# A change to a kernel

A Trainium2 kernel in raw Bass. Each change is traced through the code before it is run; then its result is given, and at the end why.

## The inputs

From the reference program:

~~~python
D_MODEL = 2048
BATCH = 1
SEQ = 256
DEPTH = 2
MIX_WIDTH = D_MODEL
HEAD_DIM = 128
ATTN_WIDTH = MIX_WIDTH // 2
N_HEADS = ATTN_WIDTH // HEAD_DIM
POOL_WIDTH = MIX_WIDTH - ATTN_WIDTH
POOL_WINDOWS = (2, 4, 8, 16)
N_POOL_GROUPS = len(POOL_WINDOWS)
POOL_GROUP = POOL_WIDTH // N_POOL_GROUPS
IN_WIDTH = 3 * ATTN_WIDTH + POOL_WIDTH
DILATED_CONFIGS = ((128, 1), (512, 4), (2048, 16))
Q_BLOCK = 64
ROPE_DIM = HEAD_DIM // 4
ROPE_THETA = 500000.0
D_FF = 4 * D_MODEL
EPS = 1e-6
NEG_BIG = -1e30
kernel_name = "hybrid_dilated_attn_multiscale_pool_encoder"
_drawn_inputs = setup_inputs
def setup_inputs(seed: int = 0) -> dict:
    key = jax.random.key(seed)
    ks = jax.random.split(key, 16)
    f32 = jnp.float32
    def gain(k, n):
        return 1.0 + 0.05 * jax.random.normal(k, (DEPTH, n), f32)
    x = jax.random.normal(ks[0], (BATCH, SEQ, D_MODEL), f32)
    positions = jnp.broadcast_to(jnp.arange(SEQ, dtype=jnp.int32), (BATCH, SEQ))
    return {
        "x": x,
        "positions": positions,
        "g_mix_pre": gain(ks[1], D_MODEL),
        "w_in": jax.random.normal(ks[2], (DEPTH, D_MODEL, IN_WIDTH), f32) * D_MODEL ** -0.5,
        "g_attn_out": gain(ks[3], ATTN_WIDTH),
        "w_pool": jax.random.normal(ks[4], (DEPTH, N_POOL_GROUPS, POOL_GROUP, POOL_GROUP), f32) * POOL_GROUP ** -0.5,
        "pool_scale": 1.0 + 0.1 * jax.random.normal(ks[5], (DEPTH, POOL_WIDTH), f32),
        "g_pool_out": gain(ks[6], POOL_WIDTH),
        "w_out": jax.random.normal(ks[7], (DEPTH, MIX_WIDTH, D_MODEL), f32) * MIX_WIDTH ** -0.5,
        "g_mix_post": gain(ks[8], D_MODEL),
        "g_ffn_pre": gain(ks[9], D_MODEL),
        "w_up": jax.random.normal(ks[10], (DEPTH, D_MODEL, D_FF), f32) * D_MODEL ** -0.5,
        "w_down": jax.random.normal(ks[11], (DEPTH, D_FF, D_MODEL), f32) * D_FF ** -0.5,
        "g_ffn_post": gain(ks[12], D_MODEL),
    }
def setup_inputs(seed=0):
    import zlib
    import numpy as np
    out = dict(_drawn_inputs(seed))
    spreads = {}
    factors = {}
    for name, (base, spread) in spreads.items():
        noise = np.random.default_rng([zlib.crc32(name.encode()), seed]).standard_normal(out[name].shape)
        drawn = base * np.exp(spread * noise) if base else spread * noise
        out[name] = __import__('jax').numpy.asarray(drawn.astype(out[name].dtype))
    for name, factor in factors.items():
        out[name] = (out[name] * factor).astype(out[name].dtype)
    return out
~~~

## The kernel

This version passes the check below. Parts that the changes do not touch are left out, as marked.

~~~python
import numpy as np
import concourse.bass as bass
from concourse import mybir
F32 = mybir.dt.float32
F32R = mybir.dt.float32r
I32 = mybir.dt.int32
ALU = mybir.AluOpType
ACT = mybir.ActivationFunctionType
AX = mybir.AxisListType
P = 128
D = 2048
SEQ = 256
DEPTH = 2
T = SEQ // P
HALF_W = D // 2
HEADS = HALF_W // 128
WINDOWS = (2, 4, 8, 16)
GROUP = HALF_W // len(WINDOWS)
D_FF = 4 * D
ROPE = 32
THETA = 500000.0
EPS = 1e-6
NEG_BIG = -1e30
CH = 512
KT = D // P
PAIRS = 4
FF_GROUPS = D_FF // D
UNITS_A = 8
CHUNKS = D // CH
HU_B1 = 2 * UNITS_A
HU_B2 = HU_B1 + CHUNKS
HU_F = HU_B2 + CHUNKS
HU_GROUP = 4 * CHUNKS
HU_LAYER = HU_F + FF_GROUPS * HU_GROUP
ACC_B1 = UNITS_A
ACC_B2 = ACC_B1 + CHUNKS
ACC_F = ACC_B2 + CHUNKS
ACC_LAYER = ACC_F + FF_GROUPS * 2 * CHUNKS
TB_Y = 4
TB_QK = 6
TB_H2 = 14
TB_F = 18
TB_LAYER = TB_F + FF_GROUPS * CHUNKS
XG_Y = 8
XG_O = 12
XG_H2 = 16
XG_LAYER = 24
SQ_Y = 8
SQ_B2 = 10
SQ_H2 = 18
SQ_F = 26
SQ_LAYER = 34
RS_X1, RS_P, RS_A, RS_POST1, RS_X2, RS_POST2 = 0, 2, 3, 4, 6, 8
RS_LAYER = 10
COL_X1, COL_P, COL_A, COL_POST1, COL_X2, COL_POST2 = 0, 2, 4, 6, 8, 10
G_MIX, G_FFN, G_ATTN, G_POOL, G_LAYER = 0, 16, 32, 40, 48
Y_ORDER = [(0, 0), (1, 0), (0, 1), (1, 1)]
def mix_order(t, c):
    return 4 * (c // 2) + 2 * t + c % 2
def ff_order(t, c):
    return 2 * c + t
BAND = P + max(WINDOWS) // 2
BAND_AT = SEQ - BAND
RING = 2 * PAIRS
RAW = PAIRS
XG_SLOTS = 2
T_INIT = 2 * CHUNKS
def trunc_bits(v, bits):
    m, e = np.frexp(v)
    return float(np.ldexp(np.trunc(np.ldexp(m, bits)), int(e) - bits))
def build(nc, x_in, positions, g_mix_pre, w_in, g_attn_out, w_pool, pool_scale, g_pool_out,
          w_out, g_mix_post, g_ffn_pre, w_up, w_down, g_ffn_post, out):
    top = [((nc.sbuf_base + 31) // 32) * 32]
    def region(nbytes):
        at = top[0]
        top[0] += (nbytes + 31) // 32 * 32
        assert top[0] <= nc.sbuf_usable_end, top[0]
        return at
    def at(name, shape, dtype, offset):
        return nc.alloc_sbuf_tensor_at(name, shape, dtype, offset=offset)
    def own(name, shape, dtype=F32):
        return at(name, shape, dtype, region(4 * int(np.prod(shape[1:]))))
    x = own("x", [P, T, D])
    raw = own("raw", [P, RAW, 2 * CH])
    w_hi = own("w_hi", [P, RING, 2 * CH], F32R)
    w_lo = own("w_lo", [P, RING, 2 * CH], F32R)
# ... lines 87 to 95 left out
    f_hi = at("f_hi", [P, KT, SEQ], F32R, r_f)
    f_lo = at("f_lo", [P, KT, SEQ], F32R, r_f + 4 * KT * SEQ)
# ... lines 98 to 110 left out
    act_f = at("act_f", [P, T, CH], F32, r_qkv)
    post_row = own("post_row", [P, D])
    r_xg = region(4 * XG_SLOTS * CH)
    xg = at("xg", [P, XG_SLOTS, CH], F32, r_xg)
    rope_tmp = at("rope_tmp", [P, 4, 4, 4, ROPE // 2], F32, r_xg)
    ident = own("ident", [P, P])
    bias = own("bias", [P, T, SEQ])
    band = own("band", [P, len(WINDOWS), T, BAND])
    rows_mix = at("rows_mix", [2 * KT, P], F32, r_f)
    rows_others = at("rows_others", [4 * KT, P], F32, r_f + 4 * P)
    gains_d = own("gains_d", [P, 2, DEPTH + 1, KT])
    gains_half = own("gains_half", [P, 2, DEPTH + 1, KT // 2])
    gain = own("gain", [P, G_LAYER])
    cos_t = own("cos_t", [P, T, ROPE // 2])
    sin_t = own("sin_t", [P, T, ROPE // 2])
    pos_i = own("pos_i", [P, T], I32)
    ss_x = own("ss_x", [P, T, CHUNKS])
    ss_post = own("ss_post", [P, T, CHUNKS])
    ss_p = own("ss_p", [P, T])
    mean_sq = own("mean_sq", [P, 12])
    rstd = own("rstd", [P, 12])
    neg_max = own("neg_max", [P, HEADS, T])
    den = own("den", [P, HEADS, T])
    rden = own("rden", [P, HEADS, T])
    minus_half = own("minus_half", [P, 2])
    ones = own("ones", [P, 1])
    warm = own("warm", [P, 1])
    rt = [own(f"rt{n}", [P, T, ROPE // 2]) for n in range(6)]
    rt_i = own("rt_i", [P, T, ROPE // 2], I32)
    pos_f = own("pos_f", [P, T])
    freq = own("freq", [P, ROPE // 2])
    acc_bank = [nc.alloc_psum_tensor(f"acc_bank{t}", [P, CH], F32) for t in range(T)]
    t_bank = [nc.alloc_psum_tensor(f"t_bank{n}", [P, CH], F32) for n in range(2)]
    s_bank = [nc.alloc_psum_tensor(f"s_bank{n}", [P, CH], F32) for n in range(2)]
    o_bank = nc.alloc_psum_tensor("o_bank", [P, CH], F32)
    ssa_bank = nc.alloc_psum_tensor("ssa_bank", [P, CH], F32)
    sem = nc.alloc_semaphore
    gains_loaded, others_loaded, pos_loaded = (sem("gains_loaded"), sem("others_loaded"),
                                               sem("pos_loaded"))
    ones_made, warm_done = sem("ones_made"), sem("warm_done")
    x_loaded = [sem(f"x_loaded{n}") for n in range(3)]
    raw_loaded = [sem(f"raw_loaded{p}") for p in range(RAW)]
    pool_w_loaded, scale_loaded = sem("pool_w_loaded"), sem("scale_loaded")
    post_row_loaded = sem("post_row_loaded")
    stored = sem("stored")
    hi_made, lo_made, w_used = sem("hi_made"), sem("lo_made"), sem("w_used")
    acc_done = sem("acc_done")
    acc_free = [sem(f"acc_free{t}") for t in range(T)]
# ... lines 159 to 162 left out
    sq_done, mean_ready, rstd_ready = sem("sq_done"), sem("mean_ready"), sem("rstd_ready")
    post_ready = sem("post_ready")
    f_ready, fhi_made, flo_made = sem("f_ready"), sem("fhi_made"), sem("flo_made")
    setup_done, gains_turned, gains_ready, gain_ready = (sem("setup_done"), sem("gains_turned"),
                                                         sem("gains_ready"), sem("gain_ready"))
    ident_made, table_step, band_ready, bias_ready = (sem("ident_made"), sem("table_step"),
                                                      sem("band_ready"), sem("bias_ready"))
    angle_ready, rope_table_ready = sem("angle_ready"), sem("rope_table_ready")
    pooled_done, pooled_ready, y_done, y_ready = (sem("pooled_done"), sem("pooled_ready"),
                                                  sem("y_done"), sem("y_ready"))
    rope_step = sem("rope_step")
    s_done, score_ready, max_ready = sem("s_done"), sem("score_ready"), sem("max_ready")
    exp_done, rden_ready, prob_ready = sem("exp_done"), sem("rden_ready"), sem("prob_ready")
    o_done, o_squared, o_summed = sem("o_done"), sem("o_squared"), sem("o_summed")
    ssa_done = sem("ssa_done")
    def h_cols(t):
        return slice(t * P, (t + 1) * P)
    def c_cols(c):
        return slice(c * CH, (c + 1) * CH)
    ld = bass.ds
    def f_out(dst, u, t):
        return dst[:, ld(u * 4, 4), h_cols(t)]
    def result_stands(eng, t, result, hu):
        if t == 0:
            eng.wait_ge(acc_done, result + 1)
        else:
            eng.wait_ge(w_used, RING + PAIRS * hu + PAIRS)
    with nc.Block() as block:
        @block.sync
        def _(sp):
            sp.dma_start(rows_mix[:, :], g_mix_pre.rearrange("l (k p) -> (l k) p", p=P)
                         ).then_inc(gains_loaded, 16)
            x_rows = x_in[0].rearrange("(t p) d -> t p d", p=P)
            sp.dma_start(x[:, 0, 0:D // 2], x_rows[0][:, 0:D // 2]).then_inc(x_loaded[0], 16)
            def load_half(w, l, row, col, hu):
                for p in range(PAIRS):
                    sp.wait_ge(lo_made, hu * PAIRS + p + 1)
                    src = w[ld(l, 1), ld(row + p * 2 * P, 2 * P), ld(col, CH)]
                    sp.dma_start(raw[:, p, :].rearrange("p (k c) -> p k c", k=2),
                                 src.rearrange("a (k p) c -> p (a k) c", p=P)
                                 ).then_inc(raw_loaded[p], 16)
            def load_unit(w, l, row, col, hu):
                load_half(w, l, row, col, hu)
                load_half(w, l, row + HALF_W, col, hu + 1)
            def load_post_row(g, l):
                src = g[ld(l, 1), :].to_broadcast([P, D])
                sp.dma_start(post_row[:, :], src).then_inc(post_row_loaded, 16)
            def load_group(l, g):
                hu = l * HU_LAYER + HU_F + g * HU_GROUP
                with sp.Fori(0, CHUNKS) as u:
                    load_unit(w_up, l, 0, g * D + u * CH, hu + u * 2)
                with sp.Fori(0, CHUNKS) as c:
                    load_unit(w_down, l, g * D, c * CH, hu + 2 * CHUNKS + c * 2)
            with sp.Fori(0, DEPTH) as l:
                hu = l * HU_LAYER
                with sp.Fori(0, 2) as u:
                    load_unit(w_in, l, 0, 3 * HALF_W + u * CH, hu + u * 2)
                sp.wait_ge(acc_done, l * ACC_LAYER + 1)
                sp.dma_start(w_pool_s[:, :, :],
                             w_pool[ld(l, 1)].rearrange("a g (c p) d -> p (a g c) d", p=P)
                             ).then_inc(pool_w_loaded, 16)
                sp.dma_start(scale_row[:, :], pool_scale[ld(l, 1), :].to_broadcast([P, HALF_W])
                             ).then_inc(scale_loaded, 16)
                with sp.Fori(0, 6) as u:
                    load_unit(w_in, l, 0, u * CH, hu + 4 + u * 2)
                sp.wait_ge(post_ready, T_INIT + l * 4 * CHUNKS)
                load_post_row(g_mix_post, l)
                with sp.Fori(0, CHUNKS) as c:
                    load_half(w_out, l, HALF_W, c * CH, hu + HU_B1 + c)
                with sp.Fori(0, CHUNKS) as c:
                    load_half(w_out, l, 0, c * CH, hu + HU_B2 + c)
                with sp.Fori(0, FF_GROUPS - 1) as g:
                    load_group(l, g)
                sp.wait_ge(post_ready, T_INIT + l * 4 * CHUNKS + 2 * CHUNKS)
                load_post_row(g_ffn_post, l)
                load_group(l, FF_GROUPS - 1)
            out_rows = out[0].rearrange("(t p) d -> t p d", p=P)
            for t in range(T):
                for c in range(CHUNKS):
                    sp.wait_ge(x_ready, 16 * DEPTH + t * CHUNKS + c + 1)
                    sp.dma_start(out_rows[t][:, c_cols(c)], x[:, t, c_cols(c)]).then_inc(stored, 16)
            sp.wait_ge(stored, 16 * T * CHUNKS)
        @block.tensor
        def _(pe):
            def pair(t, p, hu, half, hi, lo, k0, bank, first, last, result):
                slot = half * PAIRS + p
                begin, end = first and p == 0, last and p == PAIRS - 1
                if begin:
                    pe.wait_ge(acc_free[t], result + 1)
                if t == 0:
                    pe.wait_ge(lo_made, hu * PAIRS + p + 1 + RAW)
                for k in range(2):
                    kt = k0 + 2 * p + k
                    xh, xl = hi[:, kt, h_cols(t)], lo[:, kt, h_cols(t)]
                    wh = w_hi[:, slot, c_cols(k)]
                    wl = w_lo[:, slot, c_cols(k)]
                    pe.matmul(bank[:, :], xh, wh, start=begin and k == 0, stop=False)
                    pe.matmul(bank[:, :], xh, wl, start=False, stop=False)
                    mm = pe.matmul(bank[:, :], xl, wh, start=False, stop=end and k == 1)
                if t == 1:
                    mm.then_inc(w_used, 1)
                elif end:
                    mm.then_inc(acc_done, 1)
            def unit(hu, result, hi, lo, before=None):
                for n in range(4):
                    t, half = n // 2, n % 2
                    for p in range(PAIRS):
                        if before is not None:
                            before(n, p)
                        pair(t, p, hu + half, half, hi, lo, 8 * half, acc_bank[t],
                             half == 0, half == 1, result)
            def h_turns(l, h, which):
                for i in which:
                    t, c = i // CHUNKS, i % CHUNKS
                    pe.wait_ge(x_ready, l * 16 + 8 * h + i + 1)
                    if i >= 2:
                        pe.wait_ge(xg_ready, l * XG_LAYER + (0, XG_H2)[h] + i - 1)
                    for j in range(4):
                        tr = pe.transpose(t_bank[i % 2][:, h_cols(j)],
                                          x[:, t, c * CH + j * P:c * CH + (j + 1) * P],
                                          ident[:, :])
                    tr.then_inc(tb_done[i % 2], 1)
            def h_first_unit(l, h):
                def before(n, p):
                    if (n, p) == (1, 1):
                        h_turns(l, h, (4, 5))
                    if (n, p) == (2, 1):
                        h_turns(l, h, (6, 7))
                    if p % 2 == 0:
                        pe.wait_ge(st_lo, XG_SLOTS + l * XG_LAYER + (0, XG_H2)[h]
                                   + 2 * n + p // 2 + 1)
                return before
            pe.sem_inc(w_used, RING)
            for n in range(2):
                pe.sem_inc(acc_free[n], 1)
            pe.wait_ge(ident_made, 2)
            pe.wait_ge(gains_loaded, 16)
# ... lines 300 to 306 left out
            with pe.Fori(0, DEPTH) as l:
# ... lines 308 to 328 left out
                def pool_out(g):
                    pe.wait_ge(pooled_ready, l * 4 + g + 1)
                    if g < 2:
                        pe.wait_ge(pooled_ready, l * 4 + g + 3)
                    else:
                        pe.wait_ge(y_ready, l * 4 + g - 1)
                    for t in range(T):
                        for ct in range(2):
                            mm = pe.matmul(s_bank[g % 2][:, t * GROUP:(t + 1) * GROUP],
                                           pooled_t[:, 2 * g + ct, h_cols(t)],
                                           w_pool_s[:, 2 * g + ct, :], start=ct == 0, stop=ct == 1)
                    mm.then_inc(y_done, 1)
                def y_turn(i):
                    t, c = Y_ORDER[i]
                    pe.wait_ge(y_ready, l * 4 + 2 * c + 2)
                    if i >= 2:
                        pe.wait_ge(xg_ready, l * XG_LAYER + XG_Y + i - 1)
                    for j in range(4):
                        tr = pe.transpose(t_bank[i % 2][:, h_cols(j)],
                                          y[:, c, t, h_cols(j)], ident[:, :])
                    tr.then_inc(tb_done[i % 2], 1)
# ... lines 350 to 364 left out
                def scores(c):
                    for e in range(2):
                        pe.wait_ge(tb_free[e], l * 8 + 2 * c + 1)
                        if c == 0:
                            pe.wait_ge(y_ready, l * 4 + 3 + e)
                        else:
                            pe.wait_ge(score_ready, l * HEADS + 2 * c + e - 1)
                        for t in range(T):
                            mm = pe.matmul(s_bank[e][:, t * SEQ:(t + 1) * SEQ],
                                           qk_t[:, e, h_cols(t)], qk_t[:, e, SEQ:2 * SEQ],
                                           start=True, stop=True)
                        mm.then_inc(s_done, 1)
                def turn_probs(c):
                    for e in range(2):
                        pe.wait_ge(prob_ready, l * HEADS + 2 * c + e + 1)
                        pe.wait_ge(tb_free[e], l * 8 + 2 * c + 1)
                        for kt in range(T):
                            for t in range(T):
                                tr = pe.transpose(
                                    t_bank[e][:, kt * SEQ + t * P:kt * SEQ + (t + 1) * P],
                                    probs[:, e, t, h_cols(kt)], ident[:, :])
                        tr.then_inc(tb_done[e], 1)
# ... lines 387 to 418 left out
                def with_v1(n, p):
                    if (n, p) == (0, 2):
                        y_turn(0)
                        y_turn(1)
                    if (n, p) == (1, 2):
                        y_turn(2)
                        y_turn(3)
                    if (n, p) == (2, 2):
                        turn_qk(0)
                    if (n, p) == (3, 0):
                        scores(0)
# ... lines 430 to 469 left out
                def turn_f(g, u, t):
                    pe.wait_ge(f_ready, l * 32 + g * 8 + u * 2 + t + 1)
                    pe.wait_ge(flo_made, l * 32 + g * 8 + u * 2 + t + 1)
                    for j in range(4):
                        tr = pe.transpose(t_bank[t][:, h_cols(j)], act_f[:, t, h_cols(j)],
                                          ident[:, :])
                    tr.then_inc(tb_done[t], 1)
                def group(g, first, last):
                    hu = hu0 + HU_F + g * HU_GROUP
                    r = a0 + ACC_F + g * (2 * CHUNKS)
                    h_before = h_first_unit(l, 1) if first else None
                    def up_first(n, p):
                        if h_before is not None:
                            h_before(n, p)
                        if (n, p) == (3, 2):
                            turn_f(g, 0, 0)
                    unit(hu, r, h_hi, h_lo, up_first)
                    with pe.Fori(1, CHUNKS) as u:
                        def up_next(n, p):
                            if (n, p) == (1, 2):
                                turn_f(g, u - 1, 1)
                            if (n, p) == (3, 2):
                                turn_f(g, u, 0)
                        unit(hu + u * 2, r + u, h_hi, h_lo, up_next)
                    def down_first(n, p):
                        if (n, p) == (1, 2):
                            turn_f(g, CHUNKS - 1, 1)
                        if p == 0:
                            pe.wait_ge(flo_made, T + l * 32 + g * 8 + (3, 7, 4, 8)[n])
                    def down_last(n, p):
                        if (n, p) in ((2, 3), (3, 1)):
                            with pe.If(l < DEPTH - 1):
                                h_turns(l + 1, 0, (0, 1) if n == 2 else (2, 3))
                    unit(hu + 2 * CHUNKS, r + CHUNKS, f_hi, f_lo, down_first)
                    with pe.Fori(1, CHUNKS - 1 if last else CHUNKS) as c:
                        unit(hu + 2 * CHUNKS + c * 2, r + CHUNKS + c, f_hi, f_lo)
                    if last:
                        unit(hu + HU_GROUP - 2, r + 2 * CHUNKS - 1, f_hi, f_lo, down_last)
                group(0, True, False)
                with pe.Fori(1, FF_GROUPS - 1) as g:
                    group(g, False, False)
                group(FF_GROUPS - 1, False, True)
        @block.scalar
        def _(act):
            def split_hi(hu, half, which=range(PAIRS)):
                for p in which:
                    act.wait_ge(raw_loaded[p], hu * 16 + 16)
                    act.wait_ge(w_used, hu * PAIRS + p + 1)
                    act.copy(w_hi[:, half * PAIRS + p, :], raw[:, p, :]).then_inc(hi_made, 1)
            def stationary_hi(i, dst, slot, k):
                act.wait_ge(xg_ready, i + 1)
                act.copy(dst, xg[:, slot, :].rearrange("p (k n) -> p k n", k=k)).then_inc(st_hi, 1)
            def h_chunks(l, h, which):
                for i in which:
                    t, c = i // CHUNKS, i % CHUNKS
                    stationary_hi(l * XG_LAYER + (0, XG_H2)[h] + i,
                                  h_hi[:, 4 * c:4 * c + 4, h_cols(t)], i % 2, 4)
            def h_squares(l, h, t):
                for c in range(CHUNKS):
                    i = t * CHUNKS + c
                    act.wait_ge(x_ready, l * 16 + 8 * h + i + 1)
                    if h or i:
                        act.wait_ge(sq_done, l * SQ_LAYER + (0, SQ_H2)[h] + i)
                    act.activation(junk[:, :], x[:, t, c_cols(c)], ACT.Square,
                                   accum_out=ss_x[:, t, c:c + 1]).then_inc(sq_done, 1)
            def h_first_unit(l, h, hu):
                split_hi(hu + 1, 1, (1, 2, 3))
                h_squares(l, h, 0)
                h_chunks(l, h, range(4, 8))
                h_squares(l, h, 1)
            def take_proj(l, u, t):
                act.wait_ge(rstd_ready, T + l * RS_LAYER + RS_X1 + t + 1)
                result_stands(act, t, l * ACC_LAYER + u, l * HU_LAYER + u * 2 + 1)
                act.mul(proj_out(u, t), acc_bank[t][:, :], rstd[:, COL_X1 + t:COL_X1 + t + 1]
                        ).then_inc(acc_free[t], 1)
            def proj_out(u, t):
                if isinstance(u, int):
                    return proj[:, u, t, :]
                return proj[:, ld(u, 1), t, :].rearrange("p a c -> p (a c)")
            act.wait_ge(ones_made, 1)
            act.copy(warm[:, :], ones[:, :]).then_inc(warm_done, 1)
            x_rows = x_in[0].rearrange("(t p) d -> t p d", p=P)
            act.wait_ge(x_loaded[0], 16)
            row = 0
            for g in (g_ffn_pre, g_attn_out, g_pool_out):
                n = DEPTH * g.shape[1] // P
# ... lines 556 to 568 left out
            with act.Fori(0, DEPTH) as l:
# ... lines 570 to 588 left out
                def take_pooled(g):
                    act.wait_ge(pooled_done, l * 4 + g + 1)
                    act.copy(pooled_t[:, 2 * g:2 * g + 2, :],
                             s_bank[g % 2][:, :].rearrange("p (c n) -> p c n", c=2)
                             ).then_inc(pooled_ready, 1)
# ... lines 594 to 608 left out
                def take_qk(c):
                    for e in range(2):
                        act.wait_ge(tb_done[e], l * TB_LAYER + TB_QK + 2 * c + 1)
                        act.copy(qk_t[:, e, :], t_bank[e][:, :]).then_inc(tb_free[e], 1)
                def exponentials(c):
                    for e in range(2):
                        h = 2 * c + e
                        act.wait_ge(max_ready, l * HEADS + h + 1)
                        for t in range(T):
                            ex = act.activation(probs[:, e, t, :], probs[:, e, t, :], ACT.Exp,
                                                bias=neg_max[:, h, t:t + 1],
                                                accum_out=den[:, h, t:t + 1])
                            ex.then_inc(exp_done, 1)
# ... lines 622 to 627 left out
                def take_probs_t(c):
                    for e in range(2):
                        act.wait_ge(tb_done[e], l * TB_LAYER + TB_QK + 2 * c + 2)
                        act.copy(probs_t[:, e, :, :],
                                 t_bank[e][:, :].rearrange("p (k n) -> p k n", k=2)
                                 ).then_inc(tb_free[e], 1)
                def take_mix(t, c):
                    act.wait_ge(rstd_ready, T + l * RS_LAYER + RS_P + 1)
                    result_stands(act, t, a0 + ACC_B1 + c, hu0 + HU_B1 + c)
                    act.mul(acc[:, t, c_cols(c)], acc_bank[t][:, :],
                            rstd[:, COL_P + t:COL_P + t + 1]).then_inc(acc_free[t], 1)
# ... lines 639 to 657 left out
                def post_square(base, n, result, t, c):
                    act.wait_ge(acc_free[t], 1 + result + 1)
                    act.wait_ge(sq_done, l * SQ_LAYER + base + n)
                    act.activation(junk[:, :], acc[:, t, ld(c * CH, CH)], ACT.Square,
                                   accum_out=ss_post[:, t, ld(c, 1)]).then_inc(sq_done, 1)
                def mix_square(t, c):
                    post_square(SQ_B2, mix_order(t, c), a0 + ACC_B2 + c, t, c)
# ... lines 665 to 676 left out
                h_chunks(l, 1, (2, 3))
                split_hi(hu_f + 1, 1, (0,))
                mix_square(1, 3)
                def activate(g, u, t):
                    act.wait_ge(rstd_ready, T + l * RS_LAYER + RS_X2 + t + 1)
                    result_stands(act, t, a0 + ACC_F + g * 8 + u,
                                  hu0 + HU_F + g * HU_GROUP + u * 2 + 1)
                    act.activation(act_f[:, t, :], acc_bank[t][:, :], ACT.Relu,
                                   scale=rstd[:, COL_X2 + t:COL_X2 + t + 1]
                                   ).then_inc(acc_free[t], 1)
                    act.wait_ge(acc_free[t], 1 + a0 + ACC_F + g * 8 + u + 1)
                    act.activation(act_f[:, t, :], act_f[:, t, :], ACT.Square
                                   ).then_inc(f_ready, 1)
                def f_chunk_hi(g, u, t):
                    act.wait_ge(tb_done[t], l * TB_LAYER + TB_F + g * 4 + u + 1)
                    act.copy(f_out(f_hi, u, t), t_bank[t][:, :].rearrange("p (k n) -> p k n", k=4)
                             ).then_inc(fhi_made, 1)
                def up_unit(g, u, hu):
                    activate(g, u, 0)
                    split_hi(hu + 2, 0)
                    f_chunk_hi(g, u, 0)
                    split_hi(hu + 3, 1, (0, 1, 2))
                    activate(g, u, 1)
                    split_hi(hu + 3, 1, (3,))
                    f_chunk_hi(g, u, 1)
                def group(g, first, last):
                    hu = hu0 + HU_F + g * HU_GROUP
                    if first:
                        h_first_unit(l, 1, hu)
                    with act.Fori(0, CHUNKS) as u:
                        up_unit(g, u, hu + u * 2)
                    if not last:
                        with act.Fori(0, CHUNKS) as c:
                            split_hi(hu + 8 + c * 2 + 2, 0)
                            split_hi(hu + 8 + c * 2 + 3, 1)
                        return
                    r = a0 + ACC_F + g * 8 + CHUNKS
                    with act.Fori(0, CHUNKS - 1) as c:
                        post_square(SQ_F, c * 2, r + c, 0, c)
                        split_hi(hu + 8 + c * 2 + 2, 0)
                        split_hi(hu + 8 + c * 2 + 3, 1)
                        post_square(SQ_F, c * 2 + 1, r + c, 1, c)
                    c = CHUNKS - 1
                    post_square(SQ_F, 2 * c, r + c, 0, c)
                    with act.If(l < DEPTH - 1):
                        split_hi(hu + HU_GROUP, 0)
                        h_chunks(l + 1, 0, (0, 1))
                        h_chunks(l + 1, 0, (2, 3))
                        split_hi(hu + HU_GROUP + 1, 1, (0,))
                    post_square(SQ_F, 2 * c + 1, r + c, 1, c)
                    act.wait_ge(sq_done, (l + 1) * SQ_LAYER)
                group(0, True, False)
                with act.Fori(1, FF_GROUPS - 1) as g:
                    group(g, False, False)
                group(FF_GROUPS - 1, False, True)
        @block.vector
        def _(dve):
            def split_lo(hu, half, which=range(PAIRS)):
                for p in which:
                    dve.wait_ge(hi_made, hu * PAIRS + p + 1)
                    slot = half * PAIRS + p
                    dve.tensor_tensor(w_lo[:, slot, :], raw[:, p, :],
                                      w_hi[:, slot, :].bitcast(F32), ALU.subtract
                                      ).then_inc(lo_made, 1)
            def scaled(i, slot, bank, g, k):
                dve.wait_ge(st_lo, i + 1)
                dve.tensor_tensor(
                    xg[:, slot, :].rearrange("p (k n) -> p k n", k=k),
                    bank[:, :].rearrange("p (k n) -> p k n", k=k),
                    gain[:, g:g + k, None].to_broadcast([P, k, CH // k]), ALU.mult
                    ).then_inc(xg_ready, 1)
            def mean(col, src):
                dve.tensor_scalar(src, src, 1.0 / D, EPS, ALU.mult, ALU.add,
                                  accum_out=mean_sq[:, col:col + 1]).then_inc(mean_ready, 1)
            def add_posts(l, h, which):
                for i in which:
                    t, c = i // CHUNKS, i % CHUNKS
                    col = (COL_POST2, COL_POST1)[h] + t
                    dve.wait_ge(rstd_ready, l * RS_LAYER + h * (RS_POST1 + T) + t + 1)
                    dve.wait_ge(post_ready, l * 4 * CHUNKS + h * (2 * CHUNKS)
                                + (ff_order, mix_order)[h](t, c) + 1)
                    dve.scalar_tensor_tensor(x[:, t, c_cols(c)], acc[:, t, c_cols(c)],
                                             rstd[:, col:col + 1], x[:, t, c_cols(c)],
                                             ALU.mult, ALU.add).then_inc(x_ready, 1)
            def h_chunks(l, h, which):
                for i in which:
                    dve.wait_ge(tb_done[i % 2], l * TB_LAYER + (0, TB_H2)[h] + i // 2 + 1)
                    scaled(l * XG_LAYER + (0, XG_H2)[h] + i, i % 2, t_bank[i % 2],
                           (G_MIX, G_FFN)[h] + 4 * (i % CHUNKS), 4)
            def mean_x(l, h, t):
                dve.wait_ge(sq_done, l * SQ_LAYER + (0, SQ_H2)[h] + 4 + 4 * t)
                mean((COL_X1, COL_X2)[h] + t, ss_x[:, t, :])
            def h_first_unit(l, h, hu):
                add_posts(l, h, (4, 5))
                split_lo(hu + 1, 1, (2, 3))
                mean_x(l, h, 0)
                h_chunks(l, h, (4, 5))
                add_posts(l, h, (6, 7))
                h_chunks(l, h, (6, 7))
            dve.sem_inc(lo_made, RAW)
            dve.sem_inc(flo_made, T)
            dve.memset(ones[:, :], 1.0).then_inc(ones_made, 1)
            dve.memset(rstd[:, :], 1.0).then_inc(setup_done, 1)
            dve.memset(acc[:, 1, :], 0.0).then_inc(setup_done, 1)
# ... lines 781 to 804 left out
            for n in range(2):
                src = s_bank[1][:, (2 + n) * KT:(3 + n) * KT]
                dve.tensor_copy(gains_half[:, n, 0:DEPTH, :],
                                src.rearrange("p (l k) -> p l k", l=DEPTH)).then_inc(gains_ready, 1)
            split_lo(1, 1, (0, 1))
            dve.wait_ge(gain_ready, 4)
# ... lines 811 to 813 left out
            with dve.Fori(0, DEPTH) as l:
# ... lines 815 to 844 left out
                def scale_pooled(g):
                    dve.wait_ge(y_done, l * 4 + g + 1)
                    row = scale_row[:, g * GROUP:(g + 1) * GROUP]
                    dve.tensor_tensor(y[:, g // 2, :, (g % 2) * GROUP:(g % 2 + 1) * GROUP],
                                      s_bank[g % 2][:, :].rearrange("p (t n) -> p t n", t=T),
                                      row[:, None, :].to_broadcast([P, T, GROUP]), ALU.mult
                                      ).then_inc(y_ready, 1)
# ... lines 852 to 866 left out
                dve.tensor_scalar(mean_sq[:, COL_P:COL_P + 2], ss_p[:, :], 1.0 / HALF_W, EPS,
                                  ALU.mult, ALU.add).then_inc(mean_ready, 1)
                def masked_scores(c):
                    for e in range(2):
# ... lines 871 to 874 left out
                        dve.scalar_tensor_tensor(
                            probs[:, e].rearrange("p t n -> p (t n)"), s_bank[e][:, :],
                            float(P) ** -0.5, bias[:, :, :].rearrange("p t n -> p (t n)"),
                            ALU.mult, ALU.add).then_inc(score_ready, 1)
                        dve.wait_ge(score_ready, l * HEADS + h + 1)
                        dve.tensor_reduce(neg_max[:, h, :], probs[:, e, :, :], AX.X, ALU.max,
                                          negate=True).then_inc(max_ready, 1)
                def normalised(c):
                    for e in range(2):
                        h = 2 * c + e
                        dve.wait_ge(exp_done, l * 2 * HEADS + 2 * h + 2)
                        dve.reciprocal(rden[:, h, :], den[:, h, :]).then_inc(rden_ready, 1)
                        dve.wait_ge(rden_ready, l * HEADS + h + 1)
                        dve.tensor_scalar(probs[:, e, 0, :], probs[:, e, 0, :], rden[:, h, 0:1],
                                          None, ALU.mult)
                        dve.tensor_scalar(probs[:, e, 1, :], probs[:, e, 1, :], rden[:, h, 1:2],
                                          None, ALU.mult).then_inc(prob_ready, 1)
                split_lo(hu0 + 16, 0)
                dve.wait_ge(bias_ready, 1)
# ... lines 894 to 913 left out
                def mixed(t, c):
                    result_stands(dve, t, a0 + ACC_B2 + c, hu0 + HU_B2 + c)
                    dve.scalar_tensor_tensor(acc[:, t, c_cols(c)],
                                             (acc_bank, s_bank)[c % 2][t][:, :],
                                             rstd[:, COL_A + t:COL_A + t + 1],
                                             acc[:, t, c_cols(c)], ALU.mult, ALU.add
                                             ).then_inc(acc_free[t], 1)
                def mean_post(base, n, col, t):
                    dve.wait_ge(sq_done, l * SQ_LAYER + base + n + 1)
                    mean(col + t, ss_post[:, t, :])
                dve.wait_ge(ssa_done, l + 1)
                dve.tensor_scalar(mean_sq[:, COL_A:COL_A + 2], ssa_bank[:, 0:2],
                                  1.0 / HALF_W, EPS, ALU.mult, ALU.add).then_inc(mean_ready, 1)
                dve.wait_ge(rstd_ready, T + l * RS_LAYER + RS_A + 1)
                mixed(0, 0)
# ... lines 929 to 947 left out
                def f_chunk_lo(g, u, t):
                    dve.wait_ge(fhi_made, l * 32 + g * 8 + u * 2 + t + 1)
                    dve.tensor_tensor(f_out(f_lo, u, t),
                                      t_bank[t][:, :].rearrange("p (k n) -> p k n", k=4),
                                      f_out(f_hi, u, t).bitcast(F32), ALU.subtract
                                      ).then_inc(flo_made, 1)
                def down_sum(g, c, t, first):
                    result_stands(dve, t, a0 + ACC_F + g * 8 + CHUNKS + c,
                                  hu0 + HU_F + g * HU_GROUP + 2 * CHUNKS + c * 2 + 1)
                    dst = acc[:, t, ld(c * CH, CH)]
                    if first:
                        dve.tensor_copy(dst, acc_bank[t][:, :]).then_inc(acc_free[t], 1)
                    else:
                        dve.tensor_tensor(dst, acc_bank[t][:, :], dst, ALU.add
                                          ).then_inc(acc_free[t], 1)
                def group(g, first, last):
                    hu = hu0 + HU_F + g * HU_GROUP
                    def up_unit(u, at_start):
                        split_lo(hu + u * 2 + 2, 0)
                        if at_start:
                            mean_x(l, 1, 1)
                        f_chunk_lo(g, u, 0)
                        split_lo(hu + u * 2 + 3, 1)
                        f_chunk_lo(g, u, 1)
                    if first:
                        h_first_unit(l, 1, hu)
                        up_unit(0, True)
                    with dve.Fori(1 if first else 0, CHUNKS) as u:
                        up_unit(u, False)
                    with dve.Fori(0, CHUNKS - 1 if last else CHUNKS) as c:
                        down_sum(g, c, 0, first)
                        split_lo(hu + 8 + c * 2 + 2, 0)
                        split_lo(hu + 8 + c * 2 + 3, 1)
                        down_sum(g, c, 1, first)
                    if not last:
                        return
                    c = CHUNKS - 1
                    for src, at_col in ((gains_d, G_MIX), (gains_half, G_ATTN)):
                        n = 2 * src.shape[3]
                        dve.tensor_copy(gain[:, at_col:at_col + n],
                                        src[:, :, ld(l + 1, 1), :].rearrange("p y a k -> p (y a) k")
                                        ).then_inc(gain_ready, 1)
                    down_sum(g, c, 0, first)
                    mean_post(SQ_F, ff_order(0, c), COL_POST2, 0)
                    add_posts(l + 1, 0, range(4))
                    with dve.If(l < DEPTH - 1):
                        dve.wait_ge(gain_ready, 4 + 2 * l + 2)
                        h_chunks(l + 1, 0, (0, 1))
                        split_lo(hu + HU_GROUP, 0, (0, 1, 2))
                        h_chunks(l + 1, 0, (2, 3))
                        split_lo(hu + HU_GROUP, 0, (3,))
                    down_sum(g, c, 1, first)
                    with dve.If(l < DEPTH - 1):
                        split_lo(hu + HU_GROUP + 1, 1, (0,))
                    mean_post(SQ_F, ff_order(1, c), COL_POST2, 1)
                    with dve.If(l < DEPTH - 1):
                        split_lo(hu + HU_GROUP + 1, 1, (1,))
                group(0, True, False)
                with dve.Fori(1, FF_GROUPS - 1) as g:
                    group(g, False, False)
                group(FF_GROUPS - 1, False, True)
            add_posts(DEPTH, 0, range(4, 8))
        @block.gpsimd
        def _(pool):
            def stationary_lo(i, hi, lo, slot, k):
                pool.wait_ge(st_hi, i + 1)
                pool.tensor_tensor(lo, xg[:, slot, :].rearrange("p (k n) -> p k n", k=k),
                                   hi.bitcast(F32), ALU.subtract).then_inc(st_lo, 1)
            def h_chunks(l, h, which):
                for i in which:
                    t, c = i // CHUNKS, i % CHUNKS
                    stationary_lo(l * XG_LAYER + (0, XG_H2)[h] + i,
                                  h_hi[:, 4 * c:4 * c + 4, h_cols(t)],
                                  h_lo[:, 4 * c:4 * c + 4, h_cols(t)], i % 2, 4)
            def h_first_unit(l, h):
                root(l, (RS_X1, RS_X2)[h], (COL_X1, COL_X2)[h])
                h_chunks(l, h, range(4, 8))
                root(l, (RS_X1, RS_X2)[h] + 1, (COL_X1, COL_X2)[h] + 1)
            def root(l, rs, col, n=1):
                pool.wait_ge(mean_ready, l * RS_LAYER + rs + 1)
                pool.tensor_tensor(rstd[:, col:col + n], mean_sq[:, col:col + n],
                                   minus_half[:, 0:n], ALU.pow).then_inc(rstd_ready, 1)
            def post_gain(l, h, t, c):
                pool.wait_ge(sq_done, l * SQ_LAYER + (SQ_F, SQ_B2)[h]
                             + (ff_order, mix_order)[h](t, c) + 1)
                part = acc[:, t, c_cols(c)]
                pool.tensor_tensor(part, part, post_row[:, c_cols(c)], ALU.mult
                                   ).then_inc(post_ready, 1)
            pool.sem_inc(st_lo, XG_SLOTS)
            pool.sem_inc(rstd_ready, T)
            pool.sem_inc(post_ready, T_INIT)
            pool.memset(ident[:, :], 0.0).then_inc(ident_made, 1)
            pool.memset(minus_half[:, :], -0.5).then_inc(table_step, 1)
            pool.wait_ge(ident_made, 1)
            pool.affine_select(ident[:, :], ident[:, :], [[-1, P]], ALU.not_equal, 1.0, base=0,
                               channel_multiplier=1).then_inc(ident_made, 1)
            pool.wait_ge(table_step, 1)
            steps = [1]
            def step(ins):
                steps[0] += 1
                ins.then_inc(table_step, 1)
                pool.wait_ge(table_step, steps[0])
            def rope_tables():
                ang, theta_c, r, turns, p1, p2 = (a[:, :, :] for a in rt)
                q = rt_i[:, :, :]
                half = ROPE // 2
                inv = THETA ** (-np.arange(0, ROPE, 2, dtype=np.float64) / ROPE)
                inv = inv.astype(np.float32)
                for n in range(half):
                    step(pool.memset(freq[:, n:n + 1], float(inv[n])))
                pool.wait_ge(pos_loaded, 16)
                step(pool.tensor_copy(pos_f[:, :], pos_i[:, :]))
                for t in range(T):
                    step(pool.tensor_scalar(rt[2][:, t, :], freq[:, :], pos_f[:, t:t + 1], None,
                                            ALU.mult))
                step(pool.memset(turns, 0.0))
                for unit in (2.0 ** 20, 2.0 ** 9):
                    step(pool.tensor_scalar(q, r, 1.0 / unit, None, ALU.mult))
                    step(pool.tensor_copy(p1, q))
# ... lines 1067 to 1121 left out
            def band_table():
# ... lines 1123 to 1127 left out
                for n, w in enumerate(WINDOWS):
# ... lines 1129 to 1134 left out
                    for jt in range(T):
# ... lines 1136 to 1142 left out
                        step(pool.tensor_tensor(b, b, eye[:, jt, :], ALU.subtract))
                pool.sem_inc(band_ready, 1)
            h_chunks(0, 0, range(4))
            with pool.Fori(0, DEPTH) as l:
                xg0 = l * XG_LAYER
                h_first_unit(l, 0)
                with pool.If(l < 1):
                    rope_tables()
                    bias_table()
                    band_table()
                for i in range(4):
                    t, c = Y_ORDER[i]
                    stationary_lo(xg0 + XG_Y + i, f_hi[:, 8 + 4 * c:12 + 4 * c, h_cols(t)],
                                  f_lo[:, 8 + 4 * c:12 + 4 * c, h_cols(t)], i % 2, 4)
                root(l, RS_P, COL_P, 2)
                for c in range(CHUNKS):
                    stationary_lo(xg0 + XG_O + c, f_hi[:, 2 * c:2 * c + 2, :],
                                  f_lo[:, 2 * c:2 * c + 2, :], c % 2, 2)
                root(l, RS_A, COL_A, 2)
                pool.wait_ge(post_row_loaded, l * 32 + 16)
                for t, c in ((0, 0), (0, 1), (1, 0), (1, 1), (0, 2)):
                    post_gain(l, 1, t, c)
                root(l, RS_POST1, COL_POST1)
                post_gain(l, 1, 0, 3)
                h_chunks(l, 1, range(4))
                post_gain(l, 1, 1, 2)
                root(l, RS_POST1 + 1, COL_POST1 + 1)
                post_gain(l, 1, 1, 3)
                h_first_unit(l, 1)
                pool.wait_ge(post_row_loaded, l * 32 + 32)
                for c in range(CHUNKS - 1):
                    for t in range(T):
                        post_gain(l, 0, t, c)
                root(l, RS_POST2, COL_POST2)
                post_gain(l, 0, 0, CHUNKS - 1)
                with pool.If(l < DEPTH - 1):
                    h_chunks(l + 1, 0, range(4))
                root(l, RS_POST2 + 1, COL_POST2 + 1)
                post_gain(l, 0, 1, CHUNKS - 1)
_INS = ("x", "positions", "g_mix_pre", "w_in", "g_attn_out", "w_pool", "pool_scale", "g_pool_out",
        "w_out", "g_mix_post", "g_ffn_pre", "w_up", "w_down", "g_ffn_post")
def kernel(**inputs):
    import concourse.bacc as bacc
    from concourse.bass_utils import run_bass_kernel_spmd
    nc = bacc.Bacc("TRN2", target_bir_lowering=False, num_devices=1, dynamic_dma_scratch_size=1024)
    arrays, args = {}, []
    for name in _INS:
        a = np.ascontiguousarray(inputs[name])
        arrays[f"in_{name}"] = a
        args.append(nc.dram_tensor(f"in_{name}", a.shape, mybir.dt.from_np(a.dtype),
                                   kind="ExternalInput").ap())
    out = nc.dram_tensor("out", (1, SEQ, D), F32, kind="ExternalOutput").ap()
    build(nc, *args, out)
    r = run_bass_kernel_spmd(nc, [arrays], core_ids=[0])
    return r.results[0]["out"]
~~~

## The check

Each version is built for the chip and then run in the instruction-level simulator with its race detector on. The run must end, and the outputs must be finite and agree with the reference within bounds. A version can fail by a data race, a semaphore race, a deadlock, NaN or inf, wrong values, a read of memory that it has not written, or a refusal by the build. The simulator fills memory that was never written with NaN and refuses most reads of bytes that still belong to an earlier tile. The race detector takes semaphore waits and drains, with what follows from them, as order. Queue order serves between TensorE's matmuls and transposes, except in the row-tile case below; on another engine it does not order a compute instruction's write after an earlier compute instruction's read, whatever the distance. It also counts as data races, when nothing orders them, two engines on one PSUM bank and 32-partition quadrant, reads included; two matmuls from different row tiles of one tiling mode into one bank and quadrant; and two Pool instructions in which different Q7 cores both read or both write the same 16 partitions, the cores being counted from each operand's start partition. A wait on an engine's compute instruction covers its earlier compute instructions. Most reads of SBUF or PSUM bytes last written under another tensor's name are refused, padding included.

## Change 1, to the kernel above

~~~diff
--- before.py
+++ after.py
@@ -135,6 +135,7 @@
     minus_half = own("minus_half", [P, 2])
     ones = own("ones", [P, 1])
     warm = own("warm", [P, 1])
+    seen = own("seen", [P, 4])
     rt = [own(f"rt{n}", [P, T, ROPE // 2]) for n in range(6)]
     rt_i = own("rt_i", [P, T, ROPE // 2], I32)
     pos_f = own("pos_f", [P, T])
@@ -175,6 +176,8 @@
     exp_done, rden_ready, prob_ready = sem("exp_done"), sem("rden_ready"), sem("prob_ready")
     o_done, o_squared, o_summed = sem("o_done"), sem("o_squared"), sem("o_summed")
     ssa_done = sem("ssa_done")
+    neg_made = sem("neg_made")
+    lo_landed = [sem(f"lo_landed{n}") for n in range(4)]
     def h_cols(t):
         return slice(t * P, (t + 1) * P)
     def c_cols(c):
@@ -187,6 +190,8 @@
             eng.wait_ge(acc_done, result + 1)
         else:
             eng.wait_ge(w_used, RING + PAIRS * hu + PAIRS)
+    def summed_unit(l, g, c):
+        return (l * (FF_GROUPS - 2) + g - 1) * (CHUNKS - 1) + c - 1
     with nc.Block() as block:
         @block.sync
         def _(sp):
@@ -263,6 +268,11 @@
                     mm.then_inc(w_used, 1)
                 elif end:
                     mm.then_inc(acc_done, 1)
+            def lo_by_dma(l, g, c):
+                def before(n, p):
+                    if n < 2 and p % 2:
+                        pe.wait_ge(lo_landed[2 * n + p // 2], 16 * summed_unit(l, g, c) + 16)
+                return before
             def unit(hu, result, hi, lo, before=None):
                 for n in range(4):
                     t, half = n // 2, n % 2
@@ -502,7 +512,8 @@
                                 h_turns(l + 1, 0, (0, 1) if n == 2 else (2, 3))
                     unit(hu + 2 * CHUNKS, r + CHUNKS, f_hi, f_lo, down_first)
                     with pe.Fori(1, CHUNKS - 1 if last else CHUNKS) as c:
-                        unit(hu + 2 * CHUNKS + c * 2, r + CHUNKS + c, f_hi, f_lo)
+                        unit(hu + 2 * CHUNKS + c * 2, r + CHUNKS + c, f_hi, f_lo,
+                             None if first or last else lo_by_dma(l, g, c))
                     if last:
                         unit(hu + HU_GROUP - 2, r + 2 * CHUNKS - 1, f_hi, f_lo, down_last)
                 group(0, True, False)
@@ -516,6 +527,12 @@
                     act.wait_ge(raw_loaded[p], hu * 16 + 16)
                     act.wait_ge(w_used, hu * PAIRS + p + 1)
                     act.copy(w_hi[:, half * PAIRS + p, :], raw[:, p, :]).then_inc(hi_made, 1)
+            def split_hi_neg(hu, half):
+                for p in range(PAIRS):
+                    split_hi(hu, half, (p,))
+                    if p % 2:
+                        act.mul(w_lo[:, half * PAIRS + p, :], raw[:, p, :], -1.0
+                                ).then_inc(neg_made, 1)
             def stationary_hi(i, dst, slot, k):
                 act.wait_ge(xg_ready, i + 1)
                 act.copy(dst, xg[:, slot, :].rearrange("p (k n) -> p k n", k=k)).then_inc(st_hi, 1)
@@ -706,9 +723,12 @@
                     with act.Fori(0, CHUNKS) as u:
                         up_unit(g, u, hu + u * 2)
                     if not last:
-                        with act.Fori(0, CHUNKS) as c:
-                            split_hi(hu + 8 + c * 2 + 2, 0)
-                            split_hi(hu + 8 + c * 2 + 3, 1)
+                        split = split_hi if first else split_hi_neg
+                        with act.Fori(0, CHUNKS - 1) as c:
+                            split(hu + 8 + c * 2 + 2, 0)
+                            split(hu + 8 + c * 2 + 3, 1)
+                        split_hi(hu + HU_GROUP, 0)
+                        split_hi(hu + HU_GROUP + 1, 1)
                         return
                     r = a0 + ACC_F + g * 8 + CHUNKS
                     with act.Fori(0, CHUNKS - 1) as c:
@@ -738,6 +758,13 @@
                     dve.tensor_tensor(w_lo[:, slot, :], raw[:, p, :],
                                       w_hi[:, slot, :].bitcast(F32), ALU.subtract
                                       ).then_inc(lo_made, 1)
+            def split_lo_even(l, g, c, hu, half):
+                for p in range(PAIRS):
+                    if p % 2 == 0:
+                        split_lo(hu, half, (p,))
+                    else:
+                        dve.wait_ge(neg_made, 4 * summed_unit(l, g, c) + 2 * half + p // 2 + 1)
+                        dve.tensor_copy(seen[:, 2 * half + p // 2:2 * half + p // 2 + 1], ones[:, :]).then_inc(lo_made, 1)
             def scaled(i, slot, bank, g, k):
                 dve.wait_ge(st_lo, i + 1)
                 dve.tensor_tensor(
@@ -974,12 +1001,20 @@
                         up_unit(0, True)
                     with dve.Fori(1 if first else 0, CHUNKS) as u:
                         up_unit(u, False)
-                    with dve.Fori(0, CHUNKS - 1 if last else CHUNKS) as c:
+                    with dve.Fori(0, CHUNKS - 1) as c:
                         down_sum(g, c, 0, first)
-                        split_lo(hu + 8 + c * 2 + 2, 0)
-                        split_lo(hu + 8 + c * 2 + 3, 1)
+                        if first or last:
+                            split_lo(hu + 8 + c * 2 + 2, 0)
+                            split_lo(hu + 8 + c * 2 + 3, 1)
+                        else:
+                            split_lo_even(l, g, c + 1, hu + 8 + c * 2 + 2, 0)
+                            split_lo_even(l, g, c + 1, hu + 8 + c * 2 + 3, 1)
                         down_sum(g, c, 1, first)
                     if not last:
+                        down_sum(g, CHUNKS - 1, 0, first)
+                        split_lo(hu + HU_GROUP, 0)
+                        split_lo(hu + HU_GROUP + 1, 1)
+                        down_sum(g, CHUNKS - 1, 1, first)
                         return
                     c = CHUNKS - 1
                     for src, at_col in ((gains_d, G_MIX), (gains_half, G_ATTN)):
@@ -1027,6 +1062,19 @@
                 pool.wait_ge(mean_ready, l * RS_LAYER + rs + 1)
                 pool.tensor_tensor(rstd[:, col:col + n], mean_sq[:, col:col + n],
                                    minus_half[:, 0:n], ALU.pow).then_inc(rstd_ready, 1)
+            def add_low_parts(l):
+                for g in range(1, FF_GROUPS - 1):
+                    for c in range(1, CHUNKS):
+                        for half in range(2):
+                            for p in (1, 3):
+                                k = 2 * half + p // 2
+                                row = g * D + half * HALF_W + p * 2 * P
+                                pool.wait_ge(neg_made, 4 * summed_unit(l, g, c) + k + 1)
+                                src = w_down[l, row:row + 2 * P, c_cols(c)]
+                                pool.dma_start(
+                                    w_lo[:, half * PAIRS + p, :].rearrange("p (k c) -> p k c", k=2),
+                                    src.rearrange("(k p) c -> p k c", p=P),
+                                    accum_op=ALU.add).then_inc(lo_landed[k], 16)
             def post_gain(l, h, t, c):
                 pool.wait_ge(sq_done, l * SQ_LAYER + (SQ_F, SQ_B2)[h]
                              + (ff_order, mix_order)[h](t, c) + 1)
@@ -1169,6 +1217,10 @@
                 root(l, RS_POST1 + 1, COL_POST1 + 1)
                 post_gain(l, 1, 1, 3)
                 h_first_unit(l, 1)
+                with pool.If(l < 1):
+                    add_low_parts(0)
+                with pool.If(l > 0):
+                    add_low_parts(1)
                 pool.wait_ge(post_row_loaded, l * 32 + 32)
                 for c in range(CHUNKS - 1):
                     for t in range(T):
~~~

### Trace

1. The diff, hunk by hunk.
- New SBUF `seen` [P, 4] F32.
- New semaphores `neg_made` and `lo_landed[0..3]`.
- `summed_unit(l, g, c)` indexes units with g = 1, 2 and c = 1..3.
- TensorE `lo_by_dma`: waits on `lo_landed` before odd pairs at n = 0, 1.
- TensorE down loop: passes `lo_by_dma` in the middle groups.
- ScalarE `split_hi_neg`: for odd p also writes -raw into `w_lo` (F32R) and increments `neg_made`.
- ScalarE loop: last trip peeled, middle groups use `split_hi_neg`.
- VectorE `split_lo_even`: for odd p waits on `neg_made`, copies `ones` into a column of `seen`, increments `lo_made`.
- VectorE loop: last trip peeled.
- GpSimd `add_low_parts`: accumulating DMA from `w_down` (F32) into odd `w_lo` slots, increments `lo_landed[k]` by 16.
- GpSimd calls it after `h_first_unit(l, 1)` under two `If` blocks.

2. Counts. With FF_GROUPS = 4, `summed_unit` = (2l + g - 1)·3 + c - 1: (0,1,1) gives 0, (0,2,3) gives 5, (1,1,1) gives 6, (1,2,3) gives 11. ScalarE trip c = 0..2 splits half-units hu+10+2c and hu+11+2c, the unit TensorE calls c+1. Each unit makes four `neg_made` increments, in the order k = 0, 1, 2, 3. The waits `4 * summed_unit + k + 1` on VectorE and GpSimd name exactly those. `lo_landed[k]` gains 16 per unit and TensorE waits for 16s+16, with index `2 * n + p // 2` equal to k for n = half. `lo_made` still gains one per pair. The peeled trips restore hu+16 and hu+17. All counts agree.

3. Who releases a `w_lo` slot before ScalarE's new write? `split_hi` waits `w_used >= hu * PAIRS + p + 1`, with `w_used` preset to RING = 8. That is the t = 1 matmul of the pair eight earlier, the same slot, and its matmuls read `wl` too. The `act.mul` follows that wait on the same queue. The last earlier writer of the slot is VectorE's `split_lo` or the previous DMA, and TensorE waited for `lo_made` or `lo_landed` before those matmuls, so either precedes `w_used`. The overwrite is ordered.

4. Is `raw[:, p, :]` reloaded under the new read? SP waits `lo_made >= hu * PAIRS + p + 1`, preset RAW = 4, so it needs VectorE's increment for the same p one half-unit earlier. For odd p that increment follows the `neg_made` wait, and `neg_made` rides on the `act.mul` itself and covers the earlier `act.copy`. The reload comes after both reads.

5. The DMA's place. It follows the `neg_made` wait for its own slot, so the read-modify-write sees -raw. TensorE reads the slot after `lo_landed[k]` at t = 0; t = 1 follows in queue order. Can two DMAs be in flight on one `lo_landed[k]`? The next needs `neg_made` for unit s+1, which needs `w_used` for that slot in unit s, which follows TensorE's wait for 16s+16. One is in flight per semaphore, so the shared-semaphore hazard does not arise. At s = 3 and s = 6 the chain is only longer.

6. Can GpSimd block the others? It sits in `add_low_parts` through groups 1 and 2. Its `h_first_unit(l, 1)` is finished before, and `post_gain(l, 0, ...)` is needed only after last-group `sq_done`. SP's `post_ready` wait counts mix-phase gains already issued. No cycle forms.

7. Writes to `seen`. Column k is written once per unit by VectorE, with no wait on itself. Are the writes of unit s and s+1 ordered? `neg_made` of unit s+1, slot (half, p), needs ScalarE's `raw_loaded[p]` wait; SP issued that load after `lo_made` for pair p of the preceding half-unit. For half = 1 that increment is VectorE's column k-2 copy of unit s+1, later than column k of unit s, and it covers it. For half = 0 it is column k+2 of unit s, also later than column k of unit s. Distinct columns and this chain close it. `ones` is written by `dve.memset` at the start and covered by every later waited increment on a VectorE compute instruction.

8. Is the DMA legal? The Trainium skill, DMA: Bandwidth & Descriptors, states that accumulate and cast are each GpSimd-only, and that a float32r destination always casts. It is issued from `pool`, which meets both rules. Whether cast and accumulate may be combined, the Trainium skill does not say. The destination names each element once, dim 0 is the partition, runs are 512 elements of 4 bytes, 256 of them per side. `dynamic_dma_scratch_size=1024` is small and this is the first printed GpSimd DMA; whether that ring holds it cannot be formed from the printed lines. A refusal by the build stays possible but is not shown.

9. Values. The old low part is raw − hi, with hi = round_r(raw) from the F32R write in `act.copy`. The new `act.mul` writes -raw into an F32R tile, which gives -round_r(raw) = -hi if the rounding is symmetric in sign, as a write of that dtype is for the copy. The DMA adds the F32 weight. If the sum is formed in fp32 and then cast, the slot holds round_r(raw − hi), as before. If the source is cast before the add, the slot holds 0 and the term `xh·wl` is lost for odd pairs in 3 of 4 chunks of 2 of 4 groups of `w_down` only, a relative error of the float32r rounding on a fraction of one projection. The source rows match SP: `g * D + half * HALF_W + p * 2 * P`, for g = 1, half = 1, p = 3 rows 3840..4095, columns `c_cols(c)`, layout "(k p) c -> p k c". The addresses agree.

10. The wait on even pairs. TensorE's `lo_made >= hu * PAIRS + p + 1 + RAW` is met in VectorE's order, even and odd alike. For odd p it also implies `hi_made`, through `neg_made`. For even p, `split_lo` waits `hi_made` itself. `w_hi` is covered on both paths.

11. Neighbours on GpSimd. The DMA touches only `w_lo` odd slots and DRAM; the adjacent `root` and `post_gain` touch `rstd` and `acc`. VectorE's concurrent `split_lo` writes even slots, disjoint bytes. After unit c = 3, the peeled `split_lo(hu + HU_GROUP, 0)` rewrites odd slots after `hi_made`, hence after `w_used`, hence after `lo_landed`. Space grows by 32 bytes; the total cannot be formed since lines 87 to 110 are left out. The waits kept by the peeled loops are the same as before.

12. Weighing. No race, count mismatch or cycle follows from the printed lines. The remaining risks, in the order met, are a build refusal of the casting accumulate into F32R or of the descriptor space, then a lost low part in step 9. Neither is established. The riskiest new access is the accumulating DMA into `w_lo`, closed before by `pool.wait_ge(neg_made, 4 * summed_unit(l, g, c) + k + 1)` and after by `pe.wait_ge(lo_landed[2 * n + p // 2], ...)`. The forecast is a pass, with a refusal by the build the likeliest alternative.

Verdict before the run: it passes the check (chance of passing: 52 in 100).

### Result

The version passed the check. It also gave the right result on a Trainium2 chip.

## Why change 1 passed

A near version failed with a semaphore race:

~~~text
SemaphoreRace: DVE (I-7650) increments semaphore 117:lo_made from 205 to 206 and is not ordered after SP (I-8774)'s wait for it >= 205, which can be met by DVE (I-7632) (incremented it to 205) and also by this update: on hardware the wait may pass after either.
~~~

From that version to this one (the hunks that bear on the fault; 2 others are left out):

~~~diff
--- before.py
+++ after.py
@@ -136,4 +136,5 @@
     ones = own("ones", [P, 1])
     warm = own("warm", [P, 1])
+    seen = own("seen", [P, 4])
     rt = [own(f"rt{n}", [P, T, ROPE // 2]) for n in range(6)]
     rt_i = own("rt_i", [P, T, ROPE // 2], I32)
@@ -764,5 +765,5 @@
                     else:
                         dve.wait_ge(neg_made, 4 * summed_unit(l, g, c) + 2 * half + p // 2 + 1)
-                        dve.sem_inc(lo_made, 1)
+                        dve.tensor_copy(seen[:, 2 * half + p // 2:2 * half + p // 2 + 1], ones[:, :]).then_inc(lo_made, 1)
             def scaled(i, slot, bank, g, k):
                 dve.wait_ge(st_lo, i + 1)
~~~

The weakest place is the odd-pair increment of `lo_made` in `split_lo_even`, where VectorE has no low part to compute but must keep the count. SP's `sp.wait_ge(lo_made, hu * PAIRS + p + 1)` reads that count as "the pair RAW earlier, in the same slot of `raw`, has been read". That holds only while VectorE's increments arrive in program order.

The near version used `dve.sem_inc(lo_made, 1)`. With RAW = 4, the value 205 is pair 200: half-unit 50, p = 0, the first summed half-unit of layer 0, group 1. By that count I-7632 is the even `split_lo` subtract, and I-7650, which makes 206, is the bare increment for p = 1. The wait for 205 is the one before the load of half-unit 51, p = 0. The Trainium skill, PSUM — Partial Sum Buffer, states that a sequencer instruction, semaphore operations among them, waits only for dispatch of earlier instructions, while an attached update fires on completion; `sem_inc` is a semaphore operation. It could lift 204 to 205 while the subtract still reads `raw[:, 0, :]`, and SP would reload that slot. Harm on a chip: not run.

`dve.tensor_copy(seen[...], ones[:, :]).then_inc(lo_made, 1)` closes it. The increment rides on an engine instruction queued behind the subtract, and by the check's rule a wait on an engine's compute instruction covers its earlier compute instructions. The start-up `dve.sem_inc(lo_made, RAW)` was safe because it precedes every subtract. The chip run gave the right result.

The trace in hindsight. One sentence of step 7 is too wide: for half = 0 the increment is column k+2 of unit s only within a group. At a group's first summed unit it is that of an ordinary `split_lo` subtract, which also comes after the earlier copies, so the order holds. Steps 4 and 10 carried the outcome: they traced the `neg_made` and `lo_made` chain with correct counts. Step 10 said the wait is "met in VectorE's order" without naming why. The order exists because the increment is attached to the `seen` copy, and the trace used that, in step 7, only to order the writes to `seen`, not to show that the even subtract before it is done when SP's count is met. Step 8 left the casting accumulate and the descriptor space open; the build accepted both and the chip result was right. Step 9 left the rounding order open. The result shows values within bounds, but not which order the DMA uses. Step 11's space total rested on left-out lines.

To carry over. When a change removes an engine's work for some trips but keeps its counting semaphore, check what the remaining increment is attached to. A bare `sem_inc` behind an instruction that increments the same semaphore on completion lets a waiter's count be met by either, unless the `sem_inc` is ordered after the wait or after the increments that the wait counted; an increment on a real engine instruction keeps the order.
